# A change to a kernel

A Trainium2 kernel in raw Bass. Each change is traced through the code before it is run; then its result is given, and at the end why.

## The inputs

From the reference program:

~~~python
D_MODEL = 2048
BATCH = 1
SEQ = 256
DEPTH = 2
CHUNK = 64
N_EVEN = (DEPTH + 1) // 2
N_ODD = DEPTH // 2
DN_ALPHA = (2 * DEPTH) ** 0.25
DN_BETA = (8 * DEPTH) ** -0.25
LN_EPS = 1e-5
A_WIDTH = D_MODEL // 2
A_HEAD = 64
A_HEADS = A_WIDTH // A_HEAD
A_DECAY_LORA = 64
A_ICL_LORA = 64
A_GATE_LORA = 160
A_SIZES = (A_WIDTH, A_WIDTH, A_WIDTH, A_DECAY_LORA, A_ICL_LORA, A_GATE_LORA)
A_COLS = sum(A_SIZES)
A_GN_EPS = 64e-5
B_WIDTH = D_MODEL // 2
B_BLOCKS = 16
B_BLOCK = B_WIDTH // B_BLOCKS
B_CONV = 4
B_C = 8.0
B_COLS = 2 * B_WIDTH
EVEN_COLS = A_COLS + B_COLS
C_HEADS = 16
C_HEAD_DIM = 128
C_Q_RANK = 512
C_KV_RANK = 256
IDX_HEADS = 16
IDX_DIM = 64
TOPK_MAX = 256
Q_BLOCK = 128
ODD_SIZES = (C_Q_RANK, C_KV_RANK, IDX_DIM, IDX_HEADS)
ODD_COLS = sum(ODD_SIZES)
REL_BUCKETS = 32
REL_MAX_DIST = 128
D_FF = 5632
FFN_CONV = 3
PLE_DIM = 256
HEAD_DIM = 128
BLOCK = 128
WINDOW = 128
RMS_EPS = 1e-6
NEG_INF = -1e30
SWA_HEADS = 8
SWA_KV_HEADS = 2
MLA_HEADS = 4
MLA_V_DIM = 128
def setup_inputs(seed=0):
    out = dict(first_inputs(seed))
    for name, value in second_inputs(seed + 1).items():
        if name != "x":
            out[name + "_2"] = value
    return out
def setup_inputs(seed=0):
    import zlib
    import numpy as np
    out = dict(_drawn_inputs(seed))
    spreads = {}
    factors = {'rel_bias': 3.522,
     'ffn_conv_b': 5.077,
     'a_w2': 8.0,
     'a_a0': 6.912,
     'a_k_k': 8.0,
     'a_k_a': 8.0,
     'a_gn_g': 8.0,
     'a_gn_b': 8.0,
     'b_conv_b': 3.688,
     'b_b_r': 8.0,
     'b_b_i': 8.0,
     'c_q_norm': 8.0,
     'c_kv_norm': 8.0,
     'c_kidx_g': 8.0,
     'c_kidx_b': 8.0,
     'norm_g_2': 4.74,
     'swa_sink_2': 8.0,
     'mla_q_norm_2': 8.0,
     'mla_kv_norm_2': 8.0,
     'diff_subln_2': 8.0,
     'final_norm_2': 2.863}
    for name, (base, spread) in spreads.items():
        noise = np.random.default_rng([zlib.crc32(name.encode()), seed]).standard_normal(out[name].shape)
        drawn = base * np.exp(spread * noise) if base else spread * noise
        out[name] = __import__('jax').numpy.asarray(drawn.astype(out[name].dtype))
    for name, factor in factors.items():
        out[name] = (out[name] * factor).astype(out[name].dtype)
    return out
~~~

## The kernel

This version passes the check below. Parts that the changes do not touch are left out, as marked.

~~~python
from contextlib import ExitStack
import numpy as np
import concourse.bass as bass
from concourse import mybir
T = 256
P = 128
D = 2048
DT = D // P
DFF = 5632
FT = DFF // P
DEPTH = 2
ALPHA = float((2 * DEPTH) ** 0.25)
AT = 8
C = 64
SPL = 19456
SLOT = 4096
R3 = 3
MB = 5
FC = 11
HHW = FT * T
# ... lines 21 to 35 left out
def columns(parts):
    at, n = {}, 0
    for name, width in parts:
        at[name] = n
# ... lines 40 to 53 left out
UNITS = {"ea": (9, 1), "eb": (2, 1), "ec": (11, 1), "ev_out": (8, 1), "up0": (FT, 1), "down0": (8, 4), "pp0": (8, 0), "pg0": (8, 1),
         "od_in": (4, 1), "uq": (8, 0), "uk": (16, 0), "qidx": (4, 0), "od_out": (8, 1),
         "up1": (FT, 1), "down1": (8, 4), "pp1": (8, 0), "pg1": (8, 1),
         "in20": (6, 1), "ib0": (17, 1), "out20": (8, 1),
# ... lines 58 to 64 stand in the diff
    for name, first, n in (("ea", 0, 9), ("eb", 9, 2), ("ec", 11, 11)):
        if p // 2 < first + n:
            return name, p // 2 - first, p % 2
# ... lines 68 to 73 left out
GATE_SLOT = 12
# ... lines 75 to 79 left out
    def add(name, n=1):
# ... lines 81 to 90 left out
    for tt in range(2):
# ... lines 92 to 156 left out
def build(nc, dram, out):
# ... lines 158 to 163 left out
    PIECE0, UNIT0, STEP0 = {}, {}, {}
    piece_done = []
    HALF0 = {}
    g = u = s = halves = 0
    for name, n, _ in WEIGHTS:
        PIECE0[name], UNIT0[name], STEP0[name] = g, u, s
        if name in UNITS:
            units, per = UNITS[name]
# ... lines 172 to 180 left out
        else:
            last = {"bd": ("bd", 7), "lwa": ("la", 3), "uv": ("V", 15), "muq0": ("mq0", 2), "mukv0": ("mv0", 1),
# ... lines 183 to 188 left out
    with ctx:
        def sb(name, words):
            return ctx.enter_context(nc.sbuf_tensor(name, [P, words], F))
# ... lines 192 to 205 left out
        FR = mybir.dt.float32r
        arena = nc.sbuf_base + (-nc.sbuf_base) % 32
        sb("arena", 2 * DT * T + SCR + 2 * T)
        X = DT * T
        def named(name, at_, width, dt=F):
# ... lines 211 to 221 stand in the diff
        bank = [ctx.enter_context(nc.psum_tensor(f"bank{i}", [P, 512], F)) for i in range(R3 + MB)]
        def tiles(at, n, t=T):
            return scr[:, at:at + n * t].rearrange("p (a t) -> p a t", t=t)
        def v(name, i=0, n=1):
            return vec[:, VCOL[name] + i:VCOL[name] + i + n]
        def m(name, w=128, at=0):
            return mat[:, MCOL[name] + at:MCOL[name] + at + w]
        def spread(ap, n, w=T):
            return ap.rearrange("p (a o) -> p a o", o=1).broadcast_to([P, n, w])
# ... lines 231 to 237 stand in the diff
                 "elem", "kb_tok", "tm", "mn", "nfin", "xq", "yq", "sq",
                 "gn_c", "gn_s", "gn_e", "gn_q", "gn_r", "zv_gate", "gate_g", "in_lg", "yb_hi", "yb_lo", "yb_done",
                 "c_sq", "c_e", "c_q", "c_n", "k_c", "k_s", "k_e", "k_q", "k_n", "relu", "bv_w",
# ... lines 241 to 243 left out
        S = {n: ctx.enter_context(nc.semaphore(n)) for n in names}
# ... lines 245 to 247 left out
        bank_free = [ctx.enter_context(nc.semaphore(f"bank_free{i}")) for i in range(R3)]
# ... lines 249 to 254 left out
        def unit_bank(u):
            return bank[u % R3]
# ... lines 257 to 272 left out
        def index(k, i, scale=1):
            return (i * (R3 * scale) + k * scale) if not isinstance(i, int) else k * scale
        def at(base, k, i, per):
            return base + k * per if isinstance(i, int) else i * (R3 * per) + (base + k * per)
        def steps_of(name):
            return 8 if name[:4] == "down" else 2
        def pick(ap, idx):
            return ap[:, idx:idx + 1] if isinstance(idx, int) else ap[:, ds(idx, 1)]
        def pick_tile(ap, idx, n=1):
            return ap[:, idx:idx + n, :] if isinstance(idx, int) else ap[:, ds(idx, n), :]
# ... lines 283 to 292 left out
        SE = sumbuf[:, 0:3 * T].rearrange("p (b t) -> p b t", t=T)
# ... lines 294 to 297 left out
        YT = tiles(15104, 16)
# ... lines 299 to 301 left out
        BF = [scr[:, SPL + 4096 * t:SPL + 4096 * (t + 1)].rearrange("p (u x) -> p u x", u=16) for t in range(2)]
        GVB = [xtra[:, 1024 * t:1024 * (t + 1)].rearrange("p (u x) -> p u x", u=16) for t in range(2)]
        KF = [ring[:, SLOT + 1024 * g:SLOT + 1024 * (g + 1)].rearrange("p (u x) -> p u x", u=4) for g in range(4)]
        MN = [ring[:, SLOT + 1024 * g:SLOT + 1024 * (g + 1)].rearrange("p (u x n) -> p u x n", u=4, x=2) for g in range(4)]
# ... lines 306 to 312 left out
        XQ = scr[:, 11008:12032]
# ... lines 314 to 335 left out
        SG = scr[:, 4096:4096 + 1536].rearrange("p (b x) -> p b x", b=3)
        PR = tiles(0, 46)
# ... lines 338 to 356 left out
        WHI, WLO = ([spl_r[:, 4096 * h + o:4096 * h + o + 2048].rearrange("p (k n) -> p k n", n=P)
                     for h in range(2)] for o in (0, 2048))
# ... lines 359 to 365 stand in the diff
            return (tile + 22 if tile < 10 else tile - 10) if tile < 32 else tile
        def low_part(c):
            return HLO[:, low_slot(HCUT[c]):low_slot(HCUT[c]) + HCUT[c + 1] - HCUT[c], :]
        def hidden_part(tensor, c):
            return tensor[:, HCUT[c]:HCUT[c + 1], :]
        R_SPLIT = [name for name in SPLIT if name[:4] != "down" and name[:2] not in ("ib", "eb", "ec")]
# ... lines 372 to 375 left out
        def rtiles(tensor, at_):
            return tensor[:, at_:at_ + DT * T].rearrange("p (a t) -> p a t", t=T)
        HI_LO = {"ea": (2 * X + 8960, 2 * X + 13056), "eb": (2 * X + 8960, 2 * X + 13056),
# ... lines 379 to 387 stand in the diff
                    "pg1": (xbv, rtiles(scr_r, 5632), rtiles(scr_r, 9728))})
        for l in range(2):
# ... lines 390 to 396 stand in the diff
            LOW0[name] = n_low
            n_low += 2 * UNITS[name][0]
        LN_NEXT = ("up0", "pg0", "up1", "pg1")
        def free_of(name, k):
            u = UNIT0[name] + k
            return bank_free[u % R3], 2 * (u // R3) + 4
# ... lines 403 to 410 stand in the diff
            low = low_side(name)
            return b[:, (1 - low) * T:(2 - low) * T], b[:, low * T:(low + 1) * T]
        SU = sumbuf[:, :].rearrange("p (b x t) -> p b x t", b=R3, x=2)
        @block.sync
        def _(sp):
# ... lines 416 to 426 left out
            def embedding(l):
                sp.wait_ge(S["g_done"], STEP0[f"up{l}"] + 2)
# ... lines 429 to 504 left out
        def _(pe):
            mm = nc.tensor.matmul
            def product(name, n_units=None, k0=0, after=None):
                u0, n = UNIT0[name], R_SPLIT.index(name)
                _, rhi, rlo = RHS[name]
                tile_order = [4 * part + j for part in parts_of(name) for j in range(4)]
                def unit(k, i):
                    u = u0 + k
                    pe.wait_ge(bank_free[u % R3], i * 2 + (2 * (u // R3) + 2))
# ... lines 514 to 552 stand in the diff
                        unit(k, 0)
                else:
# ... lines 555 to 567 left out
            def wide_half(name, k, half, i, first=False, count=1):
                _, rhi, rlo = RHS[name]
                u = wide_unit(name, k, half)
                b = unit_bank(u)
# ... lines 572 to 589 stand in the diff
                           skip_group_check=True)
                pe.wait_ge(S["w_lo"], at(HALF0[name] + half + 1, k, i, 2))
# ... lines 592 to 597 stand in the diff
                _, rhi, rlo = RHS[name]
                for u in units:
                    pe.wait_ge(bank_free[u % R3], 2 * (u // R3) + 2)
                pe.wait_ge(S["w_lo"], first + 1)
                pe.wait_ge(S["w_hi"], first + 2)
                def from_high(part):
                    pe.wait_ge(S["r_hi"], 4 * n + part + 1)
                    for half, w in ((0, WHI[0]), (0, WLO[0]), (1, WHI[1])):
                        for kk in range(4 * part, 4 * part + 4):
                            fresh = kk == 0 and w is not WLO[0] and (half == 0 or len(units) == 2)
                            mm(high[half], w[:, kk, :], rhi[:, kk, :], start=fresh, stop=False, skip_group_check=True)
                def from_low(part):
                    pe.wait_ge(S["r_lo"], 4 * n + part + 1)
                    for half in range(2):
                        for kk in range(4 * part, 4 * part + 4):
                            one = mm(low[half], WHI[half][:, kk, :], rlo[:, kk, :], start=False,
                                     stop=half == 0 and kk == DT - 1, skip_group_check=True)
                        if half == 0 and part == 3:
                            one.then_inc(S["g_done"], 1)
# ... lines 617 to 630 left out
                from_low(3)
                pe.wait_ge(S["w_lo"], first + 2)
                for kk in range(DT):
# ... lines 634 to 645 stand in the diff
                unit(k0, 0, k0 == 0)
                last = n_pieces or UNITS[name][0]
                if k0:
                    for k in range(k0 + 1, last):
                        unit(k, 0)
# ... lines 651 to 680 stand in the diff
                for half, terms in pairs:
                    for n, (lhsT, rhs) in enumerate(terms):
                        one = mm(unit_bank(u)[:, half * T:(half + 1) * T], lhsT, rhs, start=n == 0,
                                 stop=n == len(terms) - 1)
                one.then_inc(S["g_done"], 1)
# ... lines 686 to 701 left out
            def norm_sums(n, name, x, res, k):
                mean, var = (f"ln{n}_mean", 0), (f"ln{n}_var", 0)
                if k == 4:
                    b = open_job(mean)
                    pe.wait_ge(S["ln_sum"], n + 1)
                    done(acc(b[:, 0:T], [(m("ones"), x[:, i, :]) for i in range(2)]))
# ... lines 708 to 714 stand in the diff
                    b = job_bank(JOB[var])
# ... lines 716 to 725 stand in the diff
                        one = mm(b[:, 0:T], m("ones"), x[:, i, :], start=False, stop=i == 15, skip_group_check=True)
                    done(one)
# ... lines 728 to 744 left out
            def first_piece():
                _, rhi, _ = RHS["ea"]
# ... lines 747 to 751 left out
                for q in range(4):
                    pe.wait_ge(S["r_hi"], 4 * n + q + 1)
                    pe.wait_ge(S["r_lo"], 4 * n + q + 1)
                    for half in range(2):
                        main, _ = sums(banks[half], "ea")
# ... lines 757 to 760 left out
                        for kk in range(4 * q, 4 * q + 4):
                            mm(banks[half][:, :], WHI[half][:, kk, :], pair("ea", kk), start=kk == 0, stop=False,
                               skip_group_check=True)
# ... lines 764 to 767 left out
                        for kk in range(4 * q, 4 * q + 4):
                            one = mm(main, WLO[half][:, kk, :], rhi[:, kk, :], start=False, stop=kk == DT - 1,
                                     skip_group_check=True)
# ... lines 771 to 1283 left out
        def _(act):
            A = nc.scalar.activation
            count = [0]
            def unit_wait(name, k, i):
                act.wait_ge(S["g_done"], at(STEP0[name] + steps_of(name), k, i, steps_of(name)))
            def rhs(name, first=0, last=4):
                src, hi, _ = RHS[name]
                for part in parts_of(name)[first:last]:
# ... lines 1292 to 1294 left out
                    A(hi[:, sl, :], src[:, sl, :], ACT.Copy).then_inc(S["r_hi"], 1)
            def fresh(name, k):
# ... lines 1297 to 1304 stand in the diff
                    if not nxt:
                        continue
                    hi = RHS[nxt][1][:, i, :]
                    one = A(hi, src[:, i, :], ACT.Copy) if n is None else A(hi, src[:, i, :], ACT.Copy, scale=v("ng", 16 * n + i))
                    if i % 4 == 3:
                        one.then_inc(S["r_hi"], 1)
# ... lines 1311 to 1315 left out
            def split(name, k, i, per=1, which=(0, 1), count=1, steps=None):
                g = PIECE0[name] + k
                high, _, kt = halves_of(name)
# ... lines 1319 to 1322 left out
                for half in which:
                    if k or not isinstance(i, int):
                        act.wait_ge(S["g_done"], steps or value(STEP0[name] - 1 + half))
                    elif HALF0[name]:
                        last = SPLIT[SPLIT.index(name) - 1]
                        mixed = halves_of(last)[2] != kt
# ... lines 1329 to 1337 left out
            def down(l):
# ... lines 1339 to 1347 left out
            def walk(name, n, unit, k0=0):
# ... lines 1349 to 1354 left out
                    body(n - 1, 0)
                else:
# ... lines 1357 to 1363 stand in the diff
            def walk_wide(name, n, head, unit, k0=0):
                def body(k, i):
# ... lines 1366 to 1379 left out
            def normed(name, n, x, res):
                down_, nxt, l = name[:4] == "down", LN_NEXT[n], n // 2
# ... lines 1382 to 1390 left out
                def square(first, last):
                    A(x[:, first:last, :], res[:, first:last, :], ACT.Square).then_inc(S["ln_sq"], 1)
                def embedded(k):
                    u = UNIT0[f"pp{l}"] + k
                    act.wait_ge(S["g_done"], STEP0[f"pp{l}"] + k + 1)
                    A(PP[:, 2 * k:2 * k + 2, :], unit_bank(u)[:, :].rearrange("p (a t) -> p a t", a=2), ACT.Copy)\
                        .then_inc(bank_free[u % R3], 2)
                def high(part):
                    act.wait_ge(S["ln_y"], 4 * n + part + 1)
                    for i in range(4 * part, 4 * part + 4):
                        A(x[:, i, :], x[:, i, :], ACT.Identity, bias=v(bias, DT * l + i), scale=v(gain, DT * l + i))\
                            .then_inc(S["x_act"], 1)
# ... lines 1403 to 1423 stand in the diff
                act.wait_ge(S["ln_var"], n + 1)
                A(RV, RV, ACT.Sqrt, bias=v("eps")).then_inc(S["ln_std"], 1)
# ... lines 1426 to 1437 left out
            def ffn(l, x):
                name = f"up{l}"
                def head(k, half, i):
                    if half == 0:
                        act.wait_ge(S["up_h"], at(l * FT + 1, k, i, 1))
                    lows(name, k, half, i, SU[:, k % R3, half, :])
                def unit(k, i):
                    for half in range(2):
                        col = 2 * FT * l + FT * half
                        summed(name, k, half, i)
                        one = A(GU[:, k % R3, half, :], SU[:, k % R3, half, :], ACT.Identity,
                                bias=pick(v("cb", col, FT), index(k, i)), scale=pick(v("cw2", col, FT), index(k, i)))
                        one.then_inc(S["up_act"], 1)
                    act.wait_ge(S["h_up"], at(4 * FT * l + 3, k, i, 4))
                    A(GU[:, k % R3, 0, :], GU[:, k % R3, 0, :], ACT.Gelu_apprx_tanh).then_inc(S["up_gelu"], 1)
# ... lines 1453 to 1462 left out
                head(FT - 1, 1, 0)
                unit(FT - 1, 0)
# ... lines 1465 to 1486 stand in the diff
            w_first = wt(0, DT, 2 * P)
            for q in range(4):
# ... lines 1489 to 1495 left out
            def project(p):
# ... lines 1497 to 1500 left out
                if p < 16 and p % 2:
                    dst = YT[:, 8 + p // 2, :]
                else:
                    dst = SE[:, p % 3, :]
# ... lines 1505 to 1754 left out
            for l in range(2):
# ... lines 1756 to 1796 left out
                for s in range(SLOTS):
# ... lines 1798 to 1855 left out
                    if s >= GATE_SLOT:
                        act.wait_ge(S["scaled"], 46 * l + 46 - SLOTS + s + 1)
                        A(G2[:, s % 3, :], SU[:, s % 3, 0, :], ACT.Tanh, scale=0.5).then_inc(S["g2_sig"], 1)
                    if s in (17, 21):
# ... lines 1860 to 1866 stand in the diff
            V = nc.vector
            chain = [0]
# ... lines 1869 to 1875 left out
            def tt(out, a, b, op):
                return V.tensor_tensor(out, a, b, op)
            def ts(out, a, s1, s2=None, op0=ALU.mult, op1=ALU.bypass):
                return V.tensor_scalar(out, a, s1, s2, op0, op1) if s2 is not None else V.tensor_scalar(out, a, s1, None, op0)
            def stt(out, a, s, b, op0=ALU.mult, op1=ALU.add):
                return V.scalar_tensor_tensor(out=out, in0=a, scalar=s, in1=b, op0=op0, op1=op1)
            def unit_wait(name, k, i):
                ve.wait_ge(S["g_done"], at(STEP0[name] + steps_of(name), k, i, steps_of(name)))
            def rhs(name, first=0, last=4):
                src, hi, lo = RHS[name]
# ... lines 1886 to 1890 left out
            def fresh_low(name, k):
                nxt, n = FOLLOWS[name]
# ... lines 1893 to 1897 left out
                for i in range(2 * k, 2 * k + 2):
                    if nxt:
                        _, hi, lo = RHS[nxt]
# ... lines 1901 to 1907 left out
            def streamed(name, unit):
                nxt = FOLLOWS[name][0]
                for k in range(8):
                    if k:
                        fresh_low(name, k - 1)
                    if k < 7:
                        split(name, k + 1, 0)
                    elif nxt:
                        split(nxt, 0, 0, 1, (0,))
                    unit(k, 0)
                fresh_low(name, 7)
                if nxt:
                    split(nxt, 0, 0, 1, (1,))
            def split(name, k, i, per=1, which=(0, 1), count=1):
                g = PIECE0[name] + k
                high, low, kt = halves_of(name)
                w = wt(g, kt, 2 * P)
                for half in which:
                    first = HALF0[name] + half + 1 + 2 * k
                    ve.wait_ge(S["w_hi"], first if isinstance(i, int) else i * (2 * R3 * per) + first)
                    tt(low[half], w[:, :, half * P:(half + 1) * P], high[half].bitcast(F), ALU.subtract)\
                        .then_inc(S["w_lo"], count)
# ... lines 1930 to 1939 left out
            def add_low(name, k, half, i, dst):
                u = wide_unit(name, k, half)
                ve.wait_ge(S["low_act"], at(LOW0[name] + half + 1, k, i, 2))
                tt(dst, sums(unit_bank(u), name)[0], dst, ALU.add).then_inc(bank_free[u % R3], 2)
            def summed(name, k, half, i):
                ve.wait_ge(*freed_unit(name, k, half, i))
# ... lines 1946 to 2277 left out
            group_norm_scale(1)
            group_norm_end(1)
            def low_hidden(l, c):
# ... lines 2281 to 2295 stand in the diff
                if down_:
                    for piece, parts in enumerate(((2,), (3, 4), (5,), ())):
                        split(name, piece, 0, 4, (0, 1) if piece else (1,))
# ... lines 2299 to 2311 left out
                def evict(k):
                    u = UNIT0[name] + k
# ... lines 2314 to 2319 stand in the diff
                        tt(res[:, pair_, :], x[:, pair_, :], made, ALU.add).then_inc(bank_free[u % R3], 2)
                    else:
                        stt(res[:, pair_, :], x[:, pair_, :], ALPHA, made).then_inc(bank_free[u % R3], 2)
                def add_squares(first, n_tiles):
                    return tt(x[:, 0:n_tiles, :], x[:, 0:n_tiles, :], x[:, first:first + n_tiles, :], ALU.add)
                for k in range(8):
                    if k < 7:
                        ahead(k, 0)
                    else:
                        ve.wait_ge(S["ln_sq"], 6 * n + 5)
                        linked(add_squares(12, 2), S["ln_add"], n + 1)
                        if not down_:
# ... lines 2332 to 2338 stand in the diff
                        else:
                            one.then_inc(S["ln_sum"], 1)
                    if k == 4:
# ... lines 2342 to 2348 stand in the diff
                    if k == 5:
                        ve.wait_ge(S["ln_sq"], 6 * n + 2)
                        link(add_squares(4, 4))
                    if k == 6:
                        ve.wait_ge(S["ln_sq"], 6 * n + 4)
# ... lines 2354 to 2385 left out
            def ffn(l, x, res):
# ... lines 2387 to 2389 left out
                def unit(k, i):
                    gu = GU[:, k % R3]
                    col = 2 * FT * l
                    ve.wait_ge(S["up_act"], at(2 * FT * l + 2, k, i, 2))
                    for tap in (1, 2):
                        for half in range(2):
                            w = pick(v(f"cw{2 - tap}", col + FT * half, FT), index(k, i))
                            stt(gu[:, half, tap:T], SU[:, k % R3, half, 0:T - tap], w, gu[:, half, tap:T])\
                                .then_inc(S["h_up"], 1)
                            ve.wait_ge(S["h_up"], at(4 * FT * l + 2 * (tap - 1) + half + 1, k, i, 4))
                    ve.wait_ge(S["up_gelu"], at(l * FT + 1, k, i, 1))
                    tt(pick_tile(HH, index(k, i)), gu[:, 0:1, :], gu[:, 1:2, :], ALU.mult).then_inc(S["up_h"], 1)
# ... lines 2402 to 2409 left out
                unit(FT - 1, 0)
                normed(f"down{l}", 2 * l + 1, x, res)
# ... lines 2412 to 2419 stand in the diff
                    ve.wait_ge(S["pg_m"], at(8 * l + 1, k, i, 1))
                    tt(pick_tile(res, idx, 2), pick_tile(x, idx, 2), sg, ALU.add).then_inc(S["pg_act"], 1)
                streamed(f"pg{l}", gate)
                ve.wait_ge(S["pg_act"], 8 * (l + 1) + R3)
                ve.engine_nop().then_inc(S["x_ready"], 1)
# ... lines 2425 to 2638 left out
                def gate(s):
                    e = s - GATE_SLOT
                    ve.wait_ge(S["g2_sig"], 16 * l + e + 1)
                    g2, su, y = G2[:, s % 3, :], SU[:, s % 3, 0, :], Y2[:, e, :]
                    link(stt(g2, g2, 1.0, su, ALU.add, ALU.mult))
                    if e < 12:
                        one = stt(y, y, 0.5, g2, ALU.mult, ALU.mult)
                    else:
                        one = stt(y, OD[:, e - 12, :], 0.5 * (1.0 - init), g2, ALU.mult, ALU.mult)
                    linked(one, S["g2_act"], 16 * l + e + 1)
# ... lines 2649 to 2769 left out
    first = np.concatenate([ev[:, 0:b0], np.repeat(zero, 96, 1)], 1)
# ... lines 2771 to 2787 left out
    d["ev_out"] = _tiled(a["ev_w_out"][0], 16, 256)
# ... lines 2789 to 2806 left out
    d["od_in"] = _tiled(np.concatenate([od[:, 0:768], od[:, 768:832], od[:, 768:832], od[:, 832:848],
                                        np.repeat(zero, 112, 1)], 1), 16, 256)[OD_PIECES]
# ... lines 2809 to 2812 left out
    d["od_out"] = _tiled(a["od_w_out"][0], 16, 256)
# ... lines 2814 to 2840 left out
    data = _layout({k: np.asarray(v) for k, v in inputs.items()})
# ... lines 2842 to 2852 left out
~~~

## The check

Each version is built for the chip and then run in the instruction-level simulator with its race detector on. The run must end, and the outputs must be finite and agree with the reference within bounds. A version can fail by a data race, a semaphore race, a deadlock, NaN or inf, wrong values, a read of memory that it has not written, or a refusal by the build. The simulator fills memory that was never written with NaN and refuses most reads of bytes that still belong to an earlier tile.

## Change 1, to the kernel above

~~~diff
--- before.py
+++ after.py
@@ -58,7 +58,8 @@
          "in21": (6, 1), "ib1": (17, 1), "out21": (8, 1)}
 SPLIT = ["ea", "eb", "ec", "ev_out", "up0", "down0", "pg0", "od_in", "od_out", "up1", "down1", "pg1",
          "in20", "ib0", "out20", "in21", "ib1", "out21"]
-WIDE = ["ea", "eb", "ec", "up0", "od_in", "up1", "in20", "ib0", "in21", "ib1"]
+WIDE = ["ea", "eb", "ec", "up0", "down0", "pg0", "od_in", "od_out", "up1", "down1", "pg1",
+        "in20", "ib0", "out20", "in21", "ib1", "out21"]
 EV_TILES = [24, 25, 26] + list(range(8, 16)) + list(range(0, 8)) + list(range(16, 24))
 EV_HALVES = 16 + len(EV_TILES)
 def place(p):
@@ -211,11 +212,11 @@
             return nc.alloc_sbuf_tensor_at(name, [P, width], dt, offset=arena + 4 * at_)
         xa, xb, scr = named("xa", 0, X), named("xb", X, X), named("scr", 2 * X, SCR)
         xa_r, xb_r = named("xa_r", 0, X, FR), named("xb_r", X, X, FR)
-        scr_r, spl_r = named("scr_r", 2 * X, SPL, FR), named("spl_r", 2 * X + SPL, 8192, FR)
-        lo_r = named("lo_r", 2 * X + HHW, HHW, FR)
+        scr_r, spl_r = named("scr_r", 2 * X, 2 * HHW, FR), named("spl_r", 2 * X + SPL, 8192, FR)
         dsp_r = named("dsp_r", 2 * X + 2 * HHW, 4 * FC * P, FR)
         rstd = named("rstd", 2 * X + SCR, 2 * T)
         all_r = named("all_r", 0, 2 * X + SCR, FR)
+        scrv = scr_r[:, :].rearrange("p (a t) -> p a t", t=T)
         allv = all_r[:, :].rearrange("p (a t) -> p a t", t=T)
         xav = xa[:, :].rearrange("p (a t) -> p a t", t=T)
         xbv = xb[:, :].rearrange("p (a t) -> p a t", t=T)
@@ -231,7 +232,7 @@
         def repeat(ap, n):
             return ap.rearrange("p (o w) -> p o w", o=1).broadcast_to([ap.shape[0], n, ap.shape[1]])
         names = ["g_done", "mb_done", "in_vec", "in_mat", "in_x", "first_hi", "first_lo", "in_p", "in_bias", "bias_out", "out_done",
-                 "dve", "act", "setup", "x_ready", "mixed", "ln_sum", "ln_add", "ln_cent", "ln_sq", "ln_var", "ln_std",
+                 "dve", "act", "setup", "x_ready", "mixed", "ln_sum", "ln_add", "ln_res", "pg_sig", "out_res", "ln_cent", "ln_sq", "ln_var", "ln_std",
                  "z_act", "z_dve", "xc_act", "xc_done", "up_act", "up_gelu", "up_h", "pg_m", "pg_act", "h_up", "lam_e",
                  "rg_sig", "rg_la", "rg_exp", "rg_a2", "rg_sqrt", "rg_gate",
                  "wa_tanh", "wa_sig", "xc_used", "kk_rec", "k_d", "kk_sq", "kk_sum", "kk_sqrt", "bon", "v_tok", "cum_l", "cum_e", "cum_d", "e_used",
@@ -359,7 +360,7 @@
         DHI, DLO = ([dsp_r[:, FC * P * (2 * h + o):FC * P * (2 * h + o + 1)].rearrange("p (k n) -> p k n", n=P)
                      for h in range(2)] for o in range(2))
         HHI = scr_r[:, 0:HHW].rearrange("p (a t) -> p a t", t=T)
-        HLO = lo_r[:, :].rearrange("p (a t) -> p a t", t=T)
+        HLO = scrv[:, FT:2 * FT, :]
         HCUT = [0, 10, 16, 22, 32, 34, FT]
         H_SPLIT = [HCUT.index(c) for c in (16, 22, 34, FT)]
         def low_slot(tile):
@@ -379,9 +380,13 @@
                  "ec": (2 * X + 8960, 2 * X + 13056), "up0": (2 * X + 12800, X),
                  "od_in": (2 * X + 15360, 0), "up1": (2 * X + 12800, 0),
                  "in20": (2 * X + 15360, X), "in21": (2 * X + 15360, X),
-                 "ib0": (2 * X + 15360, X), "ib1": (2 * X + 15360, X)}
+                 "ib0": (2 * X + 15360, X), "ib1": (2 * X + 15360, X),
+                 "pg0": (2 * X + 5632, 2 * X + 9728), "pg1": (2 * X + 5632, 2 * X + 9728),
+                 "od_out": (2 * X + 6144, 2 * X + 10240),
+                 "out20": (2 * X, 2 * X + 7680), "out21": (2 * X, 2 * X + 7680)}
         SOURCE = {"ea": xav, "eb": xav, "ec": xav, "up0": xav, "od_in": xbv, "up1": xbv, "in20": xbv, "in21": xbv, "ib0": xbv, "ib1": xbv}
-        RHS = {name: (SOURCE[name], rtiles(all_r, hi), rtiles(all_r, lo)) for name, (hi, lo) in HI_LO.items()}
+        RHS = {name: (SOURCE[name], rtiles(all_r, hi), rtiles(all_r, lo)) for name, (hi, lo) in HI_LO.items()
+               if name in SOURCE}
         RHS.update({"ev_out": (YT, rtiles(scr_r, 4864), rtiles(scr_r, 0)),
                     "pg0": (xav, rtiles(scr_r, 5632), rtiles(scr_r, 9728)),
                     "od_out": (QQ, rtiles(scr_r, 6144), rtiles(scr_r, 10240)),
@@ -390,7 +395,13 @@
             RHS[f"out2{l}"] = (Y2, rtiles(scr_r, 0), rtiles(scr_r, 7680))
         FOLLOWS = {"pg0": ("od_in", None), "pg1": ("in20", 0), "out20": ("in21", 1), "out21": (None, 2)}
         def pair(name, kk):
+            if name[:4] == "down":
+                a, b = kk, FT + low_slot(kk)
+                return scrv[:, a:b + 1:b - a, :]
             a, b = sorted(at_ // T + kk for at_ in HI_LO[name])
+            if name not in SOURCE:
+                a, b = a - 2 * X // T, b - 2 * X // T
+                return scrv[:, a:b + 1:b - a, :]
             return allv[:, a:b + 1:b - a, :]
         LOW0, n_low = {}, 0
         for name in WIDE:
@@ -403,8 +414,10 @@
         def freed_unit(name, k, half, i):
             u = wide_unit(name, k, half)
             return bank_free[u % R3], i * 4 + (2 * (u // R3) + 4)
+        def evicted(name, n, k):
+            return free_of(name, k) if name == "ev_out" else (S["ln_res"], 8 * (n - 1) + k + 1)
         def low_side(name):
-            return 0 if HI_LO[name][1] < HI_LO[name][0] else 1
+            return 0 if name in HI_LO and HI_LO[name][1] < HI_LO[name][0] else 1
         def wide_unit(name, k, half):
             return UNIT0[name] + 2 * k + half
         def sums(b, name):
@@ -514,39 +527,23 @@
                     for half in range(2):
                         out_ = unit_bank(u)[:, half * T:(half + 1) * T]
                         pe.wait_ge(S["w_hi"], at(HALF0[name] + half + 1, k, i, 2))
-                        waits = k + half == 0
-                        def high(first, last):
-                            for i_ in range(first, last):
-                                if waits and i_ % 4 == 0:
-                                    pe.wait_ge(S["r_hi"], 4 * n + i_ // 4 + 1)
-                                kk = tile_order[i_]
-                                mm(out_, WHI[half][:, kk, :], rhi[:, kk, :], start=i_ == 0, stop=False)
-                        def low(first, last):
-                            for i_ in range(first, last):
-                                if waits and i_ % 4 == 0:
-                                    pe.wait_ge(S["r_lo"], 4 * n + i_ // 4 + 1)
-                                kk = tile_order[i_]
-                                one = mm(out_, WHI[half][:, kk, :], rlo[:, kk, :], start=False,
-                                         stop=first > 0 and i_ == DT - 1)
-                            return one
-                        early = 12 if waits and name[:4] == "out2" else DT
-                        high(0, early)
-                        low(0, early)
-                        high(early, DT)
+                        for kk in tile_order:
+                            mm(out_, WHI[half][:, kk, :], rhi[:, kk, :], start=kk == tile_order[0], stop=False)
+                        for kk in tile_order:
+                            mm(out_, WHI[half][:, kk, :], rlo[:, kk, :], start=False, stop=False)
                         pe.wait_ge(S["w_lo"], at(HALF0[name] + half + 1, k, i, 2))
                         for kk in range(DT):
-                            one = mm(out_, WLO[half][:, kk, :], rhi[:, kk, :], start=False,
-                                     stop=early == DT and kk == DT - 1)
-                        if early < DT:
-                            one = low(early, DT)
+                            one = mm(out_, WLO[half][:, kk, :], rhi[:, kk, :], start=False, stop=kk == DT - 1)
                         one.then_inc(S["g_done"], 1)
                 if after:
                     for k in range(k0, UNITS[name][0]):
-                        if k == 0 and name[:2] == "pg":
-                            both_halves(name, [unit_bank(u0)[:, h * T:(h + 1) * T] for h in range(2)],
-                                        [unit_bank(u0)[:, h * T:(h + 1) * T] for h in range(2)], [u0])
+                        if name == "ev_out":
+                            unit(k, 0)
+                        elif k == 0 and name[:2] == "pg":
+                            first_unit(name)
                         else:
-                            unit(k, 0)
+                            for half in range(2):
+                                wide_half(name, k, half, 0, k + half == 0)
                         after(k)
                 elif k0:
                     for k in range(k0, UNITS[name][0]):
@@ -572,18 +569,25 @@
                 main, low = sums(b, name)
                 pe.wait_ge(bank_free[u % R3], i * 4 + (2 * (u // R3) + 2))
                 pe.wait_ge(S["w_hi"], at(HALF0[name] + half + 1, k, i, 2))
-                if first:
-                    n = R_SPLIT.index(name)
-                    for kk in range(DT):
+                early = 12 if name[:4] == "out2" else DT
+                def from_high(first_, last):
+                    for kk in range(first_, last):
                         if kk % 4 == 0:
-                            pe.wait_ge(S["r_hi"], 4 * n + kk // 4 + 1)
+                            pe.wait_ge(S["r_hi"], 4 * R_SPLIT.index(name) + kk // 4 + 1)
                         mm(main, WHI[half][:, kk, :], rhi[:, kk, :], start=kk == 0, stop=False,
                            skip_group_check=True)
-                    for kk in range(DT):
+                def from_low(first_, last):
+                    for kk in range(first_, last):
                         if kk % 4 == 0:
-                            pe.wait_ge(S["r_lo"], 4 * n + kk // 4 + 1)
-                        mm(low, WHI[half][:, kk, :], rlo[:, kk, :], start=False, stop=False,
-                           skip_group_check=True)
+                            pe.wait_ge(S["r_lo"], 4 * R_SPLIT.index(name) + kk // 4 + 1)
+                        last_ = mm(low, WHI[half][:, kk, :], rlo[:, kk, :], start=False, stop=False,
+                                   skip_group_check=True)
+                    return last_
+                if first:
+                    from_high(0, early)
+                    from_low(0, early)
+                    if early < DT:
+                        from_high(early, DT)
                 else:
                     for kk in range(DT):
                         mm(b[:, :], WHI[half][:, kk, :], pair(name, kk), start=kk == 0, stop=False,
@@ -592,6 +596,8 @@
                 for kk in range(DT):
                     one = mm(main, WLO[half][:, kk, :], rhi[:, kk, :], start=False, stop=kk == DT - 1,
                              skip_group_check=True)
+                if first and early < DT:
+                    one = from_low(early, DT)
                 one.then_inc(S["g_done"], count)
             def both_halves(name, high, low, units):
                 n, first = R_SPLIT.index(name), HALF0[name]
@@ -634,12 +640,14 @@
                     one = mm(high[1], WLO[1][:, kk, :], rhi[:, kk, :], start=False, stop=kk == DT - 1,
                              skip_group_check=True)
                 one.then_inc(S["g_done"], 1)
+            def first_unit(name):
+                units = [wide_unit(name, 0, half) for half in range(2)]
+                both = [sums(unit_bank(u), name) for u in units]
+                both_halves(name, [b[0] for b in both], [b[1] for b in both], units)
             def wide(name, n_pieces=None, k0=0):
                 def unit(k, i, first=False):
                     if first and name[:2] == "up":
-                        units = [wide_unit(name, 0, half) for half in range(2)]
-                        both = [sums(unit_bank(u), name) for u in units]
-                        both_halves(name, [b[0] for b in both], [b[1] for b in both], units)
+                        first_unit(name)
                         return
                     for half in range(2):
                         wide_half(name, k, half, i, first and half == 0)
@@ -651,30 +659,28 @@
                 else:
                     rounds(pe, last - 1, lambda k, i: unit(k + 1, i))
             def down(name, after):
-                g0, u0, l = PIECE0[name], UNIT0[name], int(name[4])
-                def unit(k, i):
-                    u = u0 + k
-                    pe.wait_ge(bank_free[u % R3], i * 2 + (2 * (u // R3) + 2))
+                l = int(name[4])
+                def unit(k):
                     for piece in range(4):
                         pe.wait_ge(S["hh_hi"], 6 * l + H_SPLIT[piece])
                         for half in range(2):
-                            out_ = unit_bank(u)[:, half * T:(half + 1) * T]
-                            ready = at(HALF0[name] + 2 * piece + half + 1, k, i, 8)
-                            first, last = not (piece or half), piece == 3
+                            u = wide_unit(name, k, half)
+                            b = unit_bank(u)
+                            main, _ = sums(b, name)
+                            if piece == 0:
+                                pe.wait_ge(bank_free[u % R3], 2 * (u // R3) + 2)
+                            ready = HALF0[name] + 8 * k + 2 * piece + half + 1
                             pe.wait_ge(S["w_hi"], ready)
                             for kk in range(FC):
-                                mm(out_, DHI[half][:, kk, :], HHI[:, piece * FC + kk, :],
-                                   start=first and kk == 0, stop=False, skip_group_check=True)
-                            for kk in range(FC):
-                                mm(out_, DHI[half][:, kk, :], HLO[:, low_slot(piece * FC + kk), :],
-                                   start=False, stop=False, skip_group_check=True)
+                                mm(b[:, :], DHI[half][:, kk, :], pair(name, piece * FC + kk),
+                                   start=piece + kk == 0, stop=False, skip_group_check=True)
                             pe.wait_ge(S["w_lo"], ready)
                             for kk in range(FC):
-                                one = mm(out_, DLO[half][:, kk, :], HHI[:, piece * FC + kk, :], start=False,
-                                         stop=last and kk == FC - 1, skip_group_check=True)
+                                one = mm(main, DLO[half][:, kk, :], HHI[:, piece * FC + kk, :], start=False,
+                                         stop=piece == 3 and kk == FC - 1, skip_group_check=True)
                             one.then_inc(S["g_done"], 1)
                 for k in range(UNITS[name][0]):
-                    unit(k, 0)
+                    unit(k)
                     after(k)
             def resident(name, k, u, pairs, stepper):
                 pe.wait_ge(bank_free[u % R3], 2 * (u // R3) + 2)
@@ -708,7 +714,7 @@
                 if k == 6:
                     b = open_job(var)
                     pe.wait_ge(S["ln_cent"], 3 * n + 3)
-                    pe.wait_ge(*free_of(name, 5))
+                    pe.wait_ge(*evicted(name, n, 5))
                     for i in range(8, 12):
                         mm(b[:, T:2 * T], m("ones"), res[:, i, :], start=i == 8, stop=False, skip_group_check=True)
                 if k == 7:
@@ -716,10 +722,10 @@
                     pe.wait_ge(S["ln_add"], n + 1)
                     for i in range(4):
                         mm(b[:, 0:T], m("ones"), x[:, i, :], start=False, stop=False, skip_group_check=True)
-                    pe.wait_ge(*free_of(name, 6))
+                    pe.wait_ge(*evicted(name, n, 6))
                     for i in range(12, 16):
                         if i == 14:
-                            pe.wait_ge(*free_of(name, 7))
+                            pe.wait_ge(*evicted(name, n, 7))
                         mm(b[:, T:2 * T], m("ones"), res[:, i, :], start=False, stop=i == 15, skip_group_check=True)
                     pe.wait_ge(S["ln_sq"], 6 * n + 6)
                     for i in range(14, 16):
@@ -1297,8 +1303,7 @@
                 if name[:2] == "pg":
                     act.wait_ge(S["pg_act"], 8 * int(name[2]) + R3 + k + 1)
                 else:
-                    u = UNIT0[name] + k
-                    act.wait_ge(bank_free[u % R3], 2 * (u // R3) + 4)
+                    act.wait_ge(S["out_res"], 8 * int(name[4]) + k + 1)
                 nxt, n = FOLLOWS[name]
                 src = xbv if name == "pg0" else xav
                 for i in range(2 * k, 2 * k + 2):
@@ -1357,7 +1362,8 @@
                     rounds(act, n, body)
             def lows(name, k, half, i, dst, count=1):
                 b = unit_bank(wide_unit(name, k, half))
-                act.wait_ge(S["g_done"], at(STEP0[name] + half + 1, k, i, 2))
+                last = steps_of(name)
+                act.wait_ge(S["g_done"], at(STEP0[name] + last - 1 + half, k, i, last))
                 A(dst, sums(b, name)[1], ACT.Copy).then_inc(S["low_act"], count)
             def summed(name, k, half, i):
                 act.wait_ge(*freed_unit(name, k, half, i))
@@ -1403,21 +1409,28 @@
                     act.wait_ge(S["x_act"], 16 * n + 4 * part + 4)
                     sl = slice(4 * part, 4 * part + 4)
                     A(RHS[nxt][1][:, sl, :], x[:, sl, :], ACT.Copy).then_inc(S["r_hi"], 1)
+                def low_sum(k, half):
+                    if name != "ev_out":
+                        if k >= R3 and half == 0:
+                            act.wait_ge(*evicted(name, n, k - R3))
+                        lows(name, k, half, 0, SU[:, k % R3, half, :])
                 for k in range(8):
                     if k < 7:
                         ahead(k, 0)
+                    low_sum(k, 0)
                     if k == 5:
                         for part in range(3):
                             act.wait_ge(S["ln_cent"], 3 * n + part + 1)
                             square(4 * part, min(4 * part + 4, 10))
                     if k >= 6:
-                        act.wait_ge(*free_of(name, k - 1))
+                        act.wait_ge(*evicted(name, n, k - 1))
                         square(2 * k - 2, 2 * k)
+                    low_sum(k, 1)
                     if k < 7:
                         ahead(k, 1)
                     elif not down_:
                         split(nxt, 0, 0, 1, (0,))
-                act.wait_ge(*free_of(name, 7))
+                act.wait_ge(*evicted(name, n, 7))
                 square(14, 16)
                 if down_:
                     embedded(0)
@@ -1465,22 +1478,28 @@
                 down(l)
                 normed(f"down{l}", 2 * l + 1, x, xbv if l == 0 else xav)
                 name2 = f"pg{l}"
-                def gate(k, i):
-                    unit_wait(name2, k, i)
-                    u = UNIT0[name2] + k
-                    act.wait_ge(S["pg_act"], at(8 * l + 1, k, i, 1))
-                    A(SG[:, k % R3, :], unit_bank(u)[:, :], ACT.Sigmoid).then_inc(bank_free[u % R3], 2)
-                streamed(name2, gate)
-            def streamed(name, unit):
+                def low_sum(k, half):
+                    if k >= R3:
+                        act.wait_ge(S["pg_sig"], 8 * l + k - R3 + 1)
+                    lows(name2, k, half, 0, SU[:, k % R3, half, :])
+                def gate(k):
+                    act.wait_ge(S["pg_act"], 8 * l + k + 1)
+                    for half in range(2):
+                        summed(name2, k, half, 0)
+                    A(SG[:, k % R3, :], SU[:, k % R3].rearrange("p x t -> p (x t)"), ACT.Sigmoid).then_inc(S["pg_sig"], 1)
+                streamed(name2, low_sum, gate)
+            def streamed(name, low_sum, unit):
                 nxt = FOLLOWS[name][0]
                 for k in range(8):
                     if k:
                         fresh(name, k - 1)
-                    if k < 7:
-                        split(name, k + 1, 0)
-                    elif nxt:
-                        split(nxt, 0, 0, 1, (0,))
-                    unit(k, 0)
+                    for half in range(2):
+                        if k < 7:
+                            split(name, k + 1, 0, 1, (half,))
+                        elif nxt and half == 0:
+                            split(nxt, 0, 0, 1, (0,))
+                        low_sum(k, half)
+                    unit(k)
                 fresh(name, 7)
                 if nxt:
                     split(nxt, 0, 0, 1, (1,))
@@ -1860,7 +1879,11 @@
                         rhs(f"out2{l}", (s - 17) // 4, (s - 17) // 4 + 1)
                 rhs(f"out2{l}", 3)
                 split(f"out2{l}", 0, 0, 1, (1,))
-                streamed(f"out2{l}", lambda k, i: None)
+                def low_sum(k, half):
+                    if k >= R3:
+                        act.wait_ge(S["out_res"], 8 * l + k - R3 + 1)
+                    lows(f"out2{l}", k, half, 0, SU[:, k % R3, half, :])
+                streamed(f"out2{l}", low_sum, lambda k: None)
             rms(2)
         @block.vector
         def _(ve):
@@ -2281,15 +2304,15 @@
                 ve.wait_ge(S["hh_r"], 6 * l + c + 1)
                 tt(low_part(c), hidden_part(HH, c), low_part(c).bitcast(F), ALU.subtract).then_inc(S["hh_lo"], 1)
             def residual(name, x, dst):
+                l = int(name[4])
                 def unit(k, i):
-                    unit_wait(name, k, i)
-                    u = UNIT0[name] + k
-                    idx = index(k, i, 2)
-                    stt(pick_tile(dst, idx, 2), pick_tile(x, idx, 2), 1.0,
-                        unit_bank(u)[:, :].rearrange("p (a t) -> p a t", a=2)).then_inc(bank_free[u % R3], 2)
+                    for half in range(2):
+                        add_low(name, k, half, 0, SU[:, k % R3, half, :])
+                        summed(name, k, half, 0)
+                    tt(dst[:, 2 * k:2 * k + 2, :], x[:, 2 * k:2 * k + 2, :], SU[:, k % R3], ALU.add)\
+                        .then_inc(S["out_res"], 1)
                 streamed(name, unit)
-                for un in range(UNIT0[name] + 5, UNIT0[name] + 8):
-                    ve.wait_ge(bank_free[un % R3], 2 * (un // R3) + 4)
+                ve.wait_ge(S["out_res"], 8 * l + 8)
                 ve.engine_nop().then_inc(S["x_ready"], 1)
             def normed(name, n, x, res):
                 down_, nxt = name[:4] == "down", LN_NEXT[n]
@@ -2314,6 +2337,16 @@
                     pair_ = slice(2 * k, 2 * k + 2)
                     if k > 4:
                         link(stt(x[:, pair_, :], x[:, pair_, :], ALPHA, repeat(SV, 2), ALU.mult, ALU.subtract))
+                    if name != "ev_out":
+                        for half in range(2):
+                            add_low(name, k, half, 0, SU[:, k % R3, half, :])
+                            summed(name, k, half, 0)
+                        if k > 4:
+                            one = tt(res[:, pair_, :], x[:, pair_, :], SU[:, k % R3], ALU.add)
+                        else:
+                            one = stt(res[:, pair_, :], x[:, pair_, :], ALPHA, SU[:, k % R3])
+                        one.then_inc(S["ln_res"], 1)
+                        return
                     unit_wait(name, k, 0)
                     made = unit_bank(u)[:, :].rearrange("p (a t) -> p a t", a=2)
                     if k > 4:
@@ -2332,7 +2365,7 @@
                             split(nxt, 0, 0, 1, (0,))
                     evict(k)
                     if 1 <= k <= 3:
-                        ve.wait_ge(*free_of(name, k))
+                        ve.wait_ge(*evicted(name, n, k))
                         one = tt(x[:, 0:2, :], (res if k == 1 else x)[:, 0:2, :], res[:, 2 * k:2 * k + 2, :], ALU.add)
                         if k < 3:
                             link(one)
@@ -2342,7 +2375,7 @@
                         key = (f"ln{n}_mean", 0)
                         b = job_wait(key)
                         linked(ts(SV, b[:, 0:T], 2.0 / D), job_free(JOB[key]), freed(JOB[key]))
-                        ve.wait_ge(*free_of(name, 4))
+                        ve.wait_ge(*evicted(name, n, 4))
                         for first, last in ((0, 4), (4, 8), (8, 10)):
                             tt(res[:, first:last, :], res[:, first:last, :], repeat(SV, last - first), ALU.subtract)\
                                 .then_inc(S["ln_cent"], 1)
@@ -2412,8 +2445,9 @@
                 for un in range(UNIT0[f"pp{l}"] + 5, UNIT0[f"pp{l}"] + 8):
                     ve.wait_ge(bank_free[un % R3], 2 * (un // R3) + 4)
                 def gate(k, i):
-                    u = UNIT0[f"pg{l}"] + k
-                    ve.wait_ge(bank_free[u % R3], i * 2 + (2 * (u // R3) + 4))
+                    for half in range(2):
+                        add_low(f"pg{l}", k, half, 0, SU[:, k % R3, half, :])
+                    ve.wait_ge(S["pg_sig"], 8 * l + k + 1)
                     sg = SG[:, k % R3, :].rearrange("p (a t) -> p a t", a=2)
                     idx = index(k, i, 2)
                     tt(sg, sg, pick_tile(PP, idx, 2), ALU.mult).then_inc(S["pg_m"], 1)
~~~

### Trace

1. Hunks in order.
- `WIDE` gains down0/1, pg0/1, od_out, out20/21; ev_out stays narrow. Touches `LOW0` and, through left-out lines 172 to 180, the unit count.
- `scr_r` widens to `2*HHW` = 22528 words; `lo_r` goes; `scrv` is its view in tiles of 256.
- Semaphores `ln_res`, `pg_sig`, `out_res` are added.
- `HLO` becomes `scrv[:, 44:88]`.
- `HI_LO` gains five names; `RHS` skips them; `pair` reads them through `scrv`.
- `evicted` and `low_side` change.
- PE: `unit` loses its `r_hi`/`r_lo` waits; `wide_half` gains `early`; `first_unit` is new; `down` uses two banks per k; `norm_sums` waits on `evicted`.
- ACT: `fresh` waits on `out_res`; `lows` uses `steps_of`; three `low_sum` functions write `SU`; `gate` reads `SU`.
- DVE: `residual`, `evict`, `gate` call `add_low` into `SU`.

2. Addresses. `lo_r` began at word 2X+11264; `scrv` tile 44 begins at 2X+44·256 = 2X+11264, the same bytes. `scr_r` ends at 2X+22528, where `dsp_r` begins; no allocation grows. It now overlaps `spl_r` (from 2X+19456), as `lo_r` did. `pair("pg0", kk)`: tiles 22+kk and 38+kk, matching `rtiles(scr_r, 5632)` and `9728`. od_out: 24+kk, 40+kk. out2: kk, 30+kk. All offsets divide by 256. `pair("down", kk)`: kk=0 gives 0 and 66; kk=10 gives 10 and 44; kk=43 gives 43 and 87, the last tile. High comes first, `low_side` is 1, so main is columns 0:256. Writers reach these bytes under `scr_r` too, through `RHS` and `low_part`.

3. Matmul flags. In `down`, `start=piece + kk == 0` starts each half's own bank with a 512-column write, one bank's worth. In `wide_half` with `first`, the start on main clears the bank's bits, so the first `from_low` matmul overwrites. The Trainium skill, "PSUM — Partial Sum Buffer", describes this idiom: one `first_mm` per bank, disjoint columns. For out2 the late `from_low(12,16)` accumulates and carries the increment. `both_halves` with two units sets `fresh` on both halves. These close.

4. Removed waits in `unit`. Is ev_out's k=0 left without `r_hi`/`r_lo`? `range(k0, ...)` allows a start past 0; the call site is left out. For od_out, `k + half == 0` supplies the waits if k0 is 0; that call is also left out.

5. Banks. Units u0+2k+half cycle over three banks; each is freed by `add_low` with +2, after `low_act` from ACT's copy, so ACT and DVE do not share a bank at once. down, k=1: half 1 is u0+3, waiting on u0's release; half 0 is u0+2. DVE's `add_low(k=0, half 0)` needs `lows`, which waits `g_done` ≥ STEP0+7, the seventh increment (piece 3, half 0). Half 1 waits STEP0+8. For k=7: STEP0+63 and +64. These match eight increments per k. On ACT `ahead(0,0)` precedes `low_sum(0,0)` and `ahead(0,1)` follows `low_sum(0,1)`; the bodies of `ahead` are left out, but neither low sum needs PE beyond k=0.

6. `ln_res` counts. `LN_NEXT` gives n=0 ev_out, 1 down0, 2 od_out, 3 down1. ev_out does not increment; down0 gives 1..8 = 8·0+k+1, od_out 9..16, down1 17..24. `low_sum(3,0)` waits `evicted(0)` before rewriting slot 0; half 1 follows on ACT behind that wait. At k=7, `evicted(4)` covers slot 1. First use of `SU` in down: ffn's last DVE reads are linked by `h_up`, and ACT waited `h_up` at 4·44·l+3 plus 4k for the last unit, i.e. three of four taps; the fourth precedes `up_h` on DVE, followed by the hidden split and PE's `g_done`. The DVE waits `h_up` after every tap, so that chain closes.

7. pg stream. ACT `low_sum(3, 0)` waits `pg_sig` ≥ 8l+1, the sigmoid's completion, which closes the rewrite of slot 0. `gate(k)` waits both `summed` counts before reading. `SG` reuse stays behind `pg_act` ≥ 8l+k+1. Cycle test at k=0: ACT splits k=1 half 0 after `g_done` STEP0+1, `lows` half 0 needs the same count, split half 1 needs STEP0+2. `both_halves` needs `w_lo` first+2, made before the stream. DVE does `split(k+1)` for both halves before `add_low`; ACT issues both splits without needing DVE's `add_low`. PE k=1 half 0 takes bank u0+2, previously a pp unit or earlier; no cycle. First writes at k<3 follow down's `ln_res` 8 (ACT waits `evicted(7)`), closed.

8. out2 stream, first writes. ACT's `low_sum(k<3)` has only the `g_done` wait before writing `SU[:, k, half]`. Prior users: DVE `gate(s)` reads `su = SU[:, s % 3, 0]` for s up to 27 (e=15): s=25 slot 1, s=26 slot 2, s=27 slot 0. The read is in the `link`ed stt, then `g2_act` 16l+16. ACT's `rhs(out2, 3)` copies Y2 tiles 12..15 and its wait lines 1292 to 1294 are left out. Independently, `g_done` STEP0+1 now follows `from_low(12,16)`, which waits `r_lo` 4n+4 from DVE, produced after Y2 tile 15. That orders slot 0's rewrite after gate 27.

9. `out_res` counts. `residual` increments once per k: 8l+k+1. ACT `fresh` waits that value before reading `src` and `low_sum(3)` waits 8l+1. PE-side: none read `dst`. DVE `fresh_low(name, k-1)` reads `src` tiles written by its own `tt` in the previous `unit`; its waits, lines 1893 to 1897, are left out and unchanged. If they go through `r_hi` from ACT, they close. `fresh` increments `r_hi` only at `i % 4 == 3`, which suggests a lagged part-wise wait, but the lines are unseen.

10. `l` capture. The out2 `low_sum` is called inside the same loop trip, so `l` is right. After out20, the in21/ib1 users of `SU`/`SE` write after ACT's `fresh(7)` wait on `out_res` 8; closed for ACT writes. After pg0, od_in's `lows` follow ACT's sigmoid, and `fresh(7)` waits `pg_act`, which follows `pg_sig` 8.

11. Norm jobs. `after(k)` at k=6 waits `evicted(5)`; at k=7 `evicted(7)` needs `lows(7,1)`, `g_done` already issued. ACT at k=6: `low_sum(6,0)`, wait `evicted(5)`, square, `low_sum(6,1)`. At k=5 ACT waits `ln_cent` between the two low sums; DVE makes it at k=4 after the mean job, which PE issues after unit 4. DVE at k=5 evicts first, needing `low_sum(5,1)`, which follows. At k=7 DVE waits `ln_sq` 6n+5, made by ACT at k=7 after `low_sum(7,0)` and `evicted(6)`; unit (7,0) needs bank of (5,1), (7,1) needs (6,0), both freed. PE's `after(6)` needs only earlier items. No cycle.

12. Operands. `SU[:, k % R3]` is [128,2,256] SBUF beside equal-shaped SBUF tiles; `add_low` takes one PSUM input. The `(x t)` merge is contiguous.

13. Weighing. No printed line yields a fault certain on every schedule. The unit doubling rests on `WIDE` in left-out lines, and ev_out's first unit and `fresh_low` rest on unseen waits. The riskiest new access is ACT's unguarded write to `SU` slot 0 at the start of out2, closed by `one = from_low(early, DT)` carrying `g_done` after the `r_lo` wait. The forecast is a pass, with a race the likeliest alternative.

Verdict before the run: it passes the check (chance of passing: 62 in 100).

### Result

The version passed the check.

## Why change 1 passed

A near version read memory that it had not written, or went out of bounds:

~~~text
RuntimeError: Attempt to read data for sbuf tensor all_r_59 (id: 31) accessed memory that's potentially conflicting with
  - scr_r_54 (line 212, 
~~~

From that version to this one:

~~~diff
--- before.py
+++ after.py
@@ -213,9 +213,9 @@
         xa, xb, scr = named("xa", 0, X), named("xb", X, X), named("scr", 2 * X, SCR)
         xa_r, xb_r = named("xa_r", 0, X, FR), named("xb_r", X, X, FR)
-        scr_r, spl_r = named("scr_r", 2 * X, SPL, FR), named("spl_r", 2 * X + SPL, 8192, FR)
-        lo_r = named("lo_r", 2 * X + HHW, HHW, FR)
+        scr_r, spl_r = named("scr_r", 2 * X, 2 * HHW, FR), named("spl_r", 2 * X + SPL, 8192, FR)
         dsp_r = named("dsp_r", 2 * X + 2 * HHW, 4 * FC * P, FR)
         rstd = named("rstd", 2 * X + SCR, 2 * T)
         all_r = named("all_r", 0, 2 * X + SCR, FR)
+        scrv = scr_r[:, :].rearrange("p (a t) -> p a t", t=T)
         allv = all_r[:, :].rearrange("p (a t) -> p a t", t=T)
         xav = xa[:, :].rearrange("p (a t) -> p a t", t=T)
@@ -361,5 +361,5 @@
                      for h in range(2)] for o in range(2))
         HHI = scr_r[:, 0:HHW].rearrange("p (a t) -> p a t", t=T)
-        HLO = lo_r[:, :].rearrange("p (a t) -> p a t", t=T)
+        HLO = scrv[:, FT:2 * FT, :]
         HCUT = [0, 10, 16, 22, 32, 34, FT]
         H_SPLIT = [HCUT.index(c) for c in (16, 22, 34, FT)]
@@ -397,7 +397,10 @@
         def pair(name, kk):
             if name[:4] == "down":
-                a, b = 2 * X // T + kk, (2 * X + HHW) // T + low_slot(kk)
-            else:
-                a, b = sorted(at_ // T + kk for at_ in HI_LO[name])
+                a, b = kk, FT + low_slot(kk)
+                return scrv[:, a:b + 1:b - a, :]
+            a, b = sorted(at_ // T + kk for at_ in HI_LO[name])
+            if name not in SOURCE:
+                a, b = a - 2 * X // T, b - 2 * X // T
+                return scrv[:, a:b + 1:b - a, :]
             return allv[:, a:b + 1:b - a, :]
         LOW0, n_low = {}, 0
~~~

The most fragile place was `pair()`, which feeds the 512-column matmuls of the newly wide names. The rule comes from the simulator and its message: most reads through one named tensor are refused while the bytes belong to another name. `RHS` writes the high and low parts of pg0/1, od_out and out20/21 through `rtiles(scr_r, ...)`, and `HHI` is a view of `scr_r`. The near version read all of these through `return allv[:, a:b + 1:b - a, :]`, a view of `all_r`. The printed part of its message, which breaks off there, names those two tensors: `all_r_59` conflicting with `scr_r_54`. The message does not name the matmul; the first `pair` read of down0 is likely.

This version routes those reads through `scrv`: `if name not in SOURCE:` subtracts `2 * X // T` = 32 tiles, so pg0 reads tiles 22+kk and 38+kk, the bytes of `rtiles(scr_r, 5632)` and `9728`. For down, one operand spans a high and a low tile, so `scr_r` grows to `2 * HHW` = 22528 words and `HLO = scrv[:, FT:2 * FT, :]` replaces `lo_r`. The `allv` return survives only for `SOURCE` names, whose `RHS` entries are written through `all_r`. The addresses are the same in both versions; neither was run on a chip.

The trace in hindsight. The forecast was right. Step 2 decided it: "Writers reach these bytes under `scr_r` too", with tiles 22/38, 24/40, 0/30 and 0/66, 10/44, 43/87 all recounting correctly. Step 13 ranked the `SU` slot 0 write as riskiest; the near version shows `pair`'s tensor name was a live risk. Step 7 is loose, not false, where bank u0+2 was "previously a pp unit or earlier": that bank's last user is unit u0−1, which is pp's last unit if `WEIGHTS`, left out, keeps the order of `UNITS`. Steps 4, 5, 8 and 9 rested on left-out lines. The pass settles, for the simulator, the doubled unit count, ev_out's first unit and the `fresh_low` waits.

To carry over. Where several named tensors alias one SBUF arena and a change merges two operands into one strided read, check that the read goes through the same name that last wrote both parts, not only that the addresses match.
